# A change to a kernel

A Trainium2 kernel in raw Bass. Each change is traced through the code before it is run; then its result is given, and at the end why.

## The inputs

From the reference program:

~~~python
D_MODEL = 1024
BATCH = 1
SEQ = 512
DEPTH = 2
GLA_HEADS = 4
GLA_DK = 64
GLA_DV = 128
GLA_GATE_RANK = 16
GLA_GATE_TAU = 16.0
GLA_CHUNK = 64
ATT_HEADS = 8
ATT_HD = 64
DILATED_BRANCHES = ((128, 1), (512, 4), (2048, 16))
GLA_QK_W = GLA_HEADS * GLA_DK
GLA_V_W = GLA_HEADS * GLA_DV
ATT_W = ATT_HEADS * ATT_HD
AB_IN_W = 2 * GLA_QK_W + 2 * GLA_V_W + GLA_GATE_RANK + 3 * ATT_W
AB_OUT_W = GLA_V_W + ATT_W
D_RNN = 1024
RNN_BLOCKS = 8
RNN_BLOCK_W = D_RNN // RNN_BLOCKS
CONV_W = 4
LRU_C = 8.0
PEER_HEADS = 8
PEER_NKEYS = 128
PEER_EXPERTS = PEER_NKEYS * PEER_NKEYS
PEER_DQ = 256
PEER_TOPK = 16
PEER_BLOCK = 128
NORM_EPS = 1e-6
N_EVEN = (DEPTH + 1) // 2
N_ODD = DEPTH // 2
kernel_name = "hybrid_gla_dilated_rglru_peer"
_drawn_inputs = setup_inputs
def setup_inputs(seed: int = 0) -> dict:
    key = jax.random.key(seed)
    ks = jax.random.split(key, 24)
    nrm = jax.random.normal
    D = D_MODEL
    lru_u = jax.random.uniform(ks[14], (N_ODD, D_RNN), minval=0.9, maxval=0.999)
    lru_a = lru_u ** (1.0 / LRU_C)
    return {
        "x": nrm(ks[0], (BATCH, SEQ, D), jnp.float32),
        "mix_norm": 1.0 + 0.02 * nrm(ks[1], (DEPTH, D)),
        "ffn_norm": 1.0 + 0.02 * nrm(ks[2], (DEPTH, D)),
        "ab_w_in": nrm(ks[3], (N_EVEN, D, AB_IN_W)) * D ** -0.5,
        "gla_w_alpha": nrm(ks[4], (N_EVEN, GLA_GATE_RANK, GLA_QK_W)) * GLA_GATE_RANK ** -0.5,
        "gla_b_alpha": 0.1 * nrm(ks[5], (N_EVEN, GLA_QK_W)),
        "gla_head_gain": 1.0 + 0.02 * nrm(ks[6], (N_EVEN, GLA_V_W)),
        "ab_w_out": nrm(ks[7], (N_EVEN, AB_OUT_W, D)) * AB_OUT_W ** -0.5,
        "c_w_in": nrm(ks[8], (N_ODD, D, 2 * D_RNN)) * D ** -0.5,
        "c_conv_w": nrm(ks[9], (N_ODD, CONV_W, D_RNN)) * CONV_W ** -0.5,
        "c_conv_b": 0.02 * nrm(ks[10], (N_ODD, D_RNN)),
        "c_w_rgate": nrm(ks[11], (N_ODD, RNN_BLOCKS, RNN_BLOCK_W, RNN_BLOCK_W)) * RNN_BLOCK_W ** -0.5,
        "c_b_rgate": 0.02 * nrm(ks[12], (N_ODD, D_RNN)),
        "c_w_igate": nrm(ks[13], (N_ODD, RNN_BLOCKS, RNN_BLOCK_W, RNN_BLOCK_W)) * RNN_BLOCK_W ** -0.5,
        "c_b_igate": 0.02 * nrm(ks[15], (N_ODD, D_RNN)),
        "c_lambda": jnp.log(lru_a) - jnp.log1p(-lru_a),
        "c_w_out": nrm(ks[16], (N_ODD, D_RNN, D)) * D_RNN ** -0.5,
        "peer_w_query": nrm(ks[17], (DEPTH, D, PEER_HEADS * PEER_DQ)) * D ** -0.5,
        "peer_sub_keys": nrm(ks[18], (DEPTH, PEER_HEADS, 2, PEER_NKEYS, PEER_DQ // 2)) * (PEER_DQ // 2) ** -0.5,
        "peer_u": nrm(ks[19], (DEPTH, PEER_EXPERTS, D)) * D ** -0.5,
        "peer_v": nrm(ks[20], (DEPTH, PEER_EXPERTS, D)) * (PEER_HEADS * PEER_TOPK) ** -0.5,
        "final_norm": 1.0 + 0.02 * nrm(ks[21], (D,)),
    }
def setup_inputs(seed=0):
    import zlib
    import numpy as np
    out = dict(_drawn_inputs(seed))
    spreads = {}
    factors = {'ffn_norm': 6.536,
     'gla_b_alpha': 2.842,
     'gla_head_gain': 5.704,
     'c_b_rgate': 64.0,
     'c_b_igate': 39.407,
     'final_norm': 7.54}
    for name, (base, spread) in spreads.items():
        noise = np.random.default_rng([zlib.crc32(name.encode()), seed]).standard_normal(out[name].shape)
        drawn = base * np.exp(spread * noise) if base else spread * noise
        out[name] = __import__('jax').numpy.asarray(drawn.astype(out[name].dtype))
    for name, factor in factors.items():
        out[name] = (out[name] * factor).astype(out[name].dtype)
    return out
~~~

## The kernel

This version passes the check below. Parts that the changes do not touch are left out, as marked.

~~~python
import math
from contextlib import ExitStack
import numpy as np
import concourse.bass as bass
from concourse import mybir
F32 = mybir.dt.float32
I32 = mybir.dt.int32
U32 = mybir.dt.uint32
ALU = mybir.AluOpType
ACT = mybir.ActivationFunctionType
AX = mybir.AxisListType
P = 128
D = 1024
KD = D // P
T = 512
NT = T // P
EPS = 1e-6
BC = 256
GH, GDK, GDV, GRANK, GCHUNK = 4, 64, 128, 16, 64
GPAIRS = GH * GDK // P
GV_W = GH * GDV
# ... lines 22 to 24 left out
RT = D // P
CONV = 4
LRU_C = 8.0
PH, PK, NKEYS = 8, 16, 128
HK = PH * PK
# ... lines 30 to 50 left out
    def at(self, name, place, shape, dt=F32):
# ... lines 52 to 61 left out
HALF = T // 2
class Room:
# ... lines 64 to 66 left out
    def part(self, name, first, shape, dt=F32):
        assert first + math.prod(shape[1:]) <= self.words, (name, first, shape)
        return self.s.at(name, self.base + first * 4, shape, dt)
    def sb(self, name, shape, dt=F32):
        first = self.next
        self.next = first + -(-math.prod(shape[1:]) // 8) * 8
        return self.part(name, first, shape, dt)
class Choice:
    PAIRS = PH // 2
    def __init__(self, nc, s, consts, scores, room):
# ... lines 77 to 79 left out
        self.at = room.sb("cand_at", [P, NCAND])
# ... lines 81 to 84 left out
        self.top = room.sb("top", [P, 2 * PH, PK])
        self.topi = room.sb("topi", [P, 2 * PH, PK], U32)
        self.best = room.sb("best", [P, PH, PK])
# ... lines 88 to 90 left out
        self.idi = room.sb("idi", [P, 2, HK], I32)
        self.gate = room.sb("gate", [P, 2, HK])
        self.den = room.sb("den", [P, PH])
        self.tick = room.sb("tick", [P, 1])
        self.links = 0
        self.chain, self.diff, self.exped, self.first, self.chosen, self.gated = (
            s.sem(f"choice_{x}") for x in ("chain", "diff", "exped", "first", "chosen", "gated"))
# ... lines 98 to 109 left out
        for values, copy, best, at in lists:
# ... lines 111 to 115 left out
        for _, copy, best, at in lists:
# ... lines 117 to 122 left out
    def candidates(self, dve, g, ks=range(2)):
        nc, n, of = self.nc, len(ks), slice(ks[0], ks[-1] + 1)
# ... lines 125 to 129 left out
        for src, dst in ((tv, self.cv), (tf, self.ci)):
            for a0, na, nb, at in CAND:
                out = dst[:, of, at:at + na * nb].rearrange("p h (a b) -> p h a b", a=na)
# ... lines 133 to 136 left out
    def greatest(self, dve, g, ks=range(2)):
        of = slice(ks[0], ks[-1] + 1)
        self.best_of(dve, [(self.cv[:, k], self.spare[:, k], self.best[:, 2 * g + k], self.posi[:, k]) for k in ks])
        self.link(dve, self.nc.vector.tensor_copy(self.posf[:, of], self.posi[:, of]))
    def places(self, dve, ks=range(2)):
        at = self.at[:].unsqueeze(1).to_broadcast([P, PK, NCAND])
# ... lines 143 to 151 left out
    def numbers(self, dve, p, g, ks=range(2)):
# ... lines 153 to 158 left out
        if ks[-1] == 0:
            copied.then_inc(self.first, 1)
            return
        copied.then_inc(self.chosen, 1)
        first = self.best[:, heads, 0:1].to_broadcast([P, 2, PK - 1])
        self.link(dve, nc.vector.tensor_tensor(self.best[:, heads, 1:], self.best[:, heads, 1:], first, ALU.subtract))
# ... lines 165 to 190 left out
class Experts:
    def __init__(self, nc, s, choice, A, consts, bank, resid, scale, gain_rows, ring, room):
# ... lines 193 to 195 left out
        self.hid = room.sb("hid", [P, HK])
        self.act_out = room.sb("act_out", [P, HK])
# ... lines 198 to 202 left out
    def pool(self, pool):
        nc = self.nc
        for p in range(2 * NT):
            for k in range(HK):
                n = p * HK + k
                if n == 0:
                    pool.wait_ge(self.choice.first, 1)
# ... lines 210 to 216 left out
    def row_inputs(self, dve, p):
        c = p % NT
        dve.wait_ge(self.gain_in, 16 if p < NT else 48)
        if p:
            dve.wait_ge(self.dotted, p * HK)
# ... lines 222 to 224 left out
    def dot(self, dve, p, k):
        n = p * HK + k
# ... lines 227 to 230 left out
    def activate(self, act, p, k):
        act.wait_ge(self.dotted, p * HK + k + 1)
        self.nc.scalar.activation(self.act_out[:, k:k + 1], self.hid[:, k:k + 1], ACT.Gelu_apprx_tanh).then_inc(self.gelued, 1)
    def place(self, dve, p, k):
        n = p * HK + k
# ... lines 236 to 242 left out
    def add(self, dve, p):
        dve.wait_ge(self.v_done, (p + 1) * HK)
# ... lines 245 to 247 left out
    def add_halves(self, dve):
        dve.wait_ge(self.half_done, 1)
        for a in range(2):
            if a:
                dve.wait_ge(self.v_done, 2 * NT * HK)
            half = self.resid[:, NT - 1, a * T:(a + 1) * T]
            self.nc.vector.tensor_tensor(half, self.ps[:, 4 + a], half, ALU.add).then_inc(self.half_added, 1)
    def sum_rows(self, pe, p, k):
        n = p * HK + k
# ... lines 257 to 260 left out
        for a in range(D // wide):
            at = a * wide
            last = self.nc.tensor.matmul(self.ps[:, 4 + at // T, at % T:at % T + wide], self.diagonal[:, n % DIAGS],
                                         self.ring[n % self.bufs][:, D + at:D + at + wide], start=k == 0, stop=k == HK - 1 and at % T + wide == T)
            if n == 2 * NT * HK - 1 and at + wide == T:
                last.then_inc(self.half_done, 1)
        last.then_inc(self.v_done, 1)
class Weights:
    def __init__(self, nc, s, bufs, bank):
        self.nc, self.bufs, self.ps = nc, bufs, bank
        self.count = len(bufs)
        self.used, self.taken = s.sem("w_used"), s.sem("w_taken")
        self.loaded = [s.sem(f"w_loaded{k}") for k in range(self.count)]
    def load(self, sp, b, src):
        if b >= self.count:
            sp.wait_ge(self.used, b - self.count + 1)
        sp.dma_start(self.bufs[b % self.count], src).then_inc(self.loaded[b % self.count], 16)
    PIECES = 2 * KD
    def product(self, pe, b, xT, by_row, pieces=range(PIECES)):
        nc = self.nc
        w = self.bufs[b % self.count].rearrange("p (k c) -> p k c", k=KD)
        for n in pieces:
            a, d = divmod(n, KD)
            out, cols = self.ps[:, b % 2, a * HALF:(a + 1) * HALF], slice(a * P, (a + 1) * P)
            if n == 0:
                pe.wait_ge(self.loaded[b % self.count], 16 * (b // self.count + 1))
# ... lines 287 to 292 left out
            if n == self.PIECES - 1:
# ... lines 294 to 342 left out
class Tail:
    def __init__(self, nc, s, A, layer, out_blocks, firsts, weights, norms, bank, resid, scores, keys, q, rows, xT, choice):
        self.nc, self.layer, self.firsts, self.w, self.norms, self.ps, self.resid = nc, layer, firsts, weights, norms, bank, resid
# ... lines 346 to 354 left out
    def sp_query(self, sp, hf):
        for i in range(PH):
# ... lines 357 to 364 left out
    def act_q(self, act, hf, i):
        b, m = self.firsts[hf] + 4 + i, hf * PH + i
# ... lines 367 to 370 left out
    def act_scores(self, act, hf, i):
        m = hf * PH + i
# ... lines 373 to 387 left out
    def rank_dve(self, dve, hf, i):
        dve.wait_ge(self.s_taken, hf * PH + i + 1)
# ... lines 390 to 392 left out
    def pe_out_piece(self, pe, hf, x, lhsT):
        i, n = divmod(x, self.w.PIECES)
        self.w.product(pe, self.firsts[hf] + i, lhsT, True, (n,))
# ... lines 396 to 404 left out
    def pe_query_piece(self, pe, hf, x, scores_at=7):
        i, n = divmod(x, self.w.PIECES)
# ... lines 407 to 411 left out
    def pe_scores(self, pe, hf, i):
        m = hf * PH + i
# ... lines 414 to 424 left out
class First:
# ... lines 426 to 431 left out
    def __init__(self, nc, s, A, weights, norms, bank, resid, ident, place, own, rows):
        self.nc, self.A, self.w, self.norms, self.ps, self.resid, self.ident = nc, A, weights, norms, bank, resid, ident
# ... lines 434 to 441 left out
        self.av = place("att_v", 8448, [P, NT, AH * AHD])
# ... lines 443 to 458 left out
        self.mixT = own("mixT", 0, [P, KD, HALF])
# ... lines 460 to 476 left out
    def sp_constants(self, sp):
        A = self.A
# ... lines 479 to 495 left out
    def in_piece(self, pe, g, x):
        i, n = divmod(x, self.w.PIECES)
# ... lines 498 to 542 left out
    def gla_out_pe(self, pe, g, t):
# ... lines 544 to 548 left out
        for h in range(GH):
# ... lines 550 to 552 left out
            for c in (2 * t, 2 * t + 1):
                half = GCHUNK * (c % 2)
                last = self.nc.tensor.matmul(self.ps[half:half + GCHUNK, o, cols], self.qd[g][r, m, c * GCHUNK:(c + 1) * GCHUNK],
# ... lines 556 to 565 left out
    def att_pe(self, pe, g, u):
# ... lines 567 to 587 left out
        if u >= 2:
# ... lines 589 to 592 left out
            for k in range(t + 1):
                last = nc.tensor.matmul(self.sums(g), self.pT[:, x % 2, k * P:(k + 1) * P],
                                        self.av[:, k, h * AHD:(h + 1) * AHD], start=k == 0, stop=k == t)
# ... lines 596 to 608 left out
    def in_act(self, act, g, i):
# ... lines 610 to 613 left out
        dst = (self.aq[:, heads] if kind in (0, 3) else self.ak[:, heads, g * HALF:(g + 1) * HALF] if kind in (1, 4) else
               self.av[:, 2 * g:2 * g + 2, cols] if kind in (2, 5) else self.qk[:, 2 * (kind - 6):2 * (kind - 6) + 2] if kind < 8 else
# ... lines 616 to 671 left out
    def mix_turn_act(self, act, g):
        for n, k in enumerate((2, 3, 0, 1)):
            act.wait_ge(self.m_turned, 4 * g + n + 1)
            self.nc.scalar.activation(self.mixT[g][:, 2 * k:2 * k + 2], self.ps[:, k].rearrange("p (a t) -> p a t", a=2),
# ... lines 676 to 738 left out
    def gla_scale_dve(self, dve, g):
# ... lines 740 to 742 left out
        for t in range(2):
            of = self.mixed[g][:, t, 0:GV_W].rearrange("p (h v) -> p h v", v=GDV)
            last = nc.vector.tensor_tensor(of, of, self.root[:, t].unsqueeze(2).to_broadcast([P, GH, GDV]), ALU.mult)
# ... lines 746 to 771 left out
class Recurrent:
    IN = 2 * RT // 2
    FIRST = (48, 68)
    def __init__(self, nc, s, A, weights, norms, tail, bank, xT, xb, gb, xc, ig, av, rows, wr, wi, experts):
        self.nc, self.A, self.w, self.norms, self.tail, self.ps, self.xT, self.xb, self.gb, self.xc = nc, A, weights, norms, tail, bank, xT, xb, gb, xc
        self.ig, self.av, self.rg, self.rows, self.wr, self.wi, self.experts = ig, av, gb, rows, wr, wi, experts
        self.cw, self.vec, self.sp8 = s.sb("conv_w", [P, RT, CONV]), s.sb("vec", [P, 4, RT]), s.sb("sp8", [P, 8, RT])
        self.hc = s.sb("h_carry", [P, RT])
        self.hx = s.sb("h_first", [P, RT])
# ... lines 781 to 791 left out
    def sp_constants(self, sp):
        A = self.A
# ... lines 794 to 811 left out
    def act_x(self, act, hf, i):
        b = self.FIRST[hf] + i
        act.wait_ge(self.w.used, b + 1)
        if i == 0 and hf:
            act.wait_ge(self.carried, 2)
        self.nc.scalar.activation(self.xb[:, 2 * i:2 * i + 2, CONV - 1:], self.w.result(b), ACT.Copy).then_inc(self.w.taken, 1)
    def act_gate_in(self, act, hf, i):
        b = self.FIRST[hf] + RT // 2 + i
        act.wait_ge(self.w.used, b + 1)
        if i == 0:
            act.wait_ge(self.bent, (hf + 1) * RT)
        self.nc.scalar.activation(self.gb[hf][:, 2 * i:2 * i + 2], self.w.result(b), ACT.Gelu_apprx_tanh).then_inc(self.w.taken, 1)
    def gate_act(self, act, hf, g):
        nc = self.nc
        act.wait_ge(self.g_done, hf * RT + g + 1)
        nc.scalar.activation(self.rg[hf][:, g], self.ps[:, 2 + g % 2, 0:HALF], ACT.Sigmoid, bias=self.vec[:, 1, g:g + 1])
        nc.scalar.activation(self.ig[hf][:, g], self.ps[:, 2 + g % 2, HALF:], ACT.Sigmoid, bias=self.vec[:, 2, g:g + 1]).then_inc(self.gated, 1)
    def decays_act(self, act, hf):
        nc = self.nc
        act.wait_ge(self.sp_there, 1)
        act.wait_ge(self.gated, (hf + 1) * RT)
        for g in range(RT):
            nc.scalar.activation(self.av[:, g], self.rg[hf][:, g], ACT.Exp, scale=self.sp8[:, 6, g:g + 1]).then_inc(self.exps, 1)
        act.wait_ge(self.exps, (hf + 1) * RT)
        if hf == 0:
            act.wait_ge(self.carried, 2)
        nc.scalar.activation(self.xb[:, :, CONV - 1:], self.av[:], ACT.Square).then_inc(self.a_squared, 1)
    def tangents_act(self, act, hf, h):
        M, x = RT // 2, 2 * hf + h
        if x:
            act.wait_ge(self.mid_read, x)
        for g in range(M):
            self.nc.scalar.activation(self.mid[:, g], self.rg[hf][:, M * h + g], ACT.Tanh, scale=self.sp8[:, 7, M * h + g:M * h + g + 1]).then_inc(self.bent, 1)
    def roots_act(self, act, hf, h):
        M, x = RT // 2, 2 * hf + h
        act.wait_ge(self.q_there, x + 1)
        self.nc.scalar.activation(self.mid, self.xb[:, M * h:M * h + M, CONV - 1:], ACT.Sqrt).then_inc(self.q_rooted, 1)
    def conv_dve(self, dve, hf, h, k):
        nc, x, cw, M = self.nc, self.xb, self.cw, RT // 2
        last = CONV - 1
        if h == 0 and k == 0:
            if hf == 0:
                nc.vector.memset(x[:, :, 0:last], 0.0).then_inc(self.carried, 1)
            dve.wait_ge(self.carried, hf + 1)
        if k == 0:
            dve.wait_ge(self.w.taken, self.FIRST[hf] + M // 2 * (h + 1))
            if h:
                dve.wait_ge(self.conved, hf * RT + M)
        for g in range(M * h, M * h + M):
            mid, tap, part = self.mid[:, g - M * h], x[:, g, last - k:last - k + HALF], cw[:, g, last - k:CONV - k]
            if k == 0:
                ins = nc.vector.tensor_scalar(mid, tap, part, self.vec[:, 0, g:g + 1], ALU.mult, ALU.add)
            elif k < 3:
                ins = nc.vector.scalar_tensor_tensor(mid, tap, part, mid, ALU.mult, ALU.add)
            else:
                nc.vector.scalar_tensor_tensor(self.xc[:, g], tap, part, mid, ALU.mult, ALU.add).then_inc(self.conved, 1)
        if k < 3:
            self.link(dve, ins)
        if hf == 0 and h == 1 and k == 3:
            dve.wait_ge(self.conved, RT)
            nc.vector.tensor_copy(x[:, :, 0:last], x[:, :, HALF:HALF + last]).then_inc(self.carried, 1)
    def bend_dve(self, dve, hf, h):
        nc, M, x = self.nc, RT // 2, 2 * hf + h
        g = slice(M * h, M * h + M)
        q, xc = self.xb[:, g, CONV - 1:], self.xc[:, g]
        dve.wait_ge(self.a_squared, hf + 1)
        dve.wait_ge(self.bent, M * (x + 1))
        nc.vector.scalar_tensor_tensor(q, q, 1.0, self.mid, ALU.add, ALU.mult).then_inc(self.q_there, 1)
        self.link(dve, nc.vector.tensor_tensor(xc, xc, self.ig[hf][:, g], ALU.mult))
    def root_dve(self, dve, hf, h):
        M, x = RT // 2, 2 * hf + h
        xc = self.xc[:, M * h:M * h + M]
        dve.wait_ge(self.q_rooted, x + 1)
        self.nc.vector.tensor_tensor(xc, xc, self.mid, ALU.mult).then_inc(self.mid_read, 1)
    def scan_dve(self, dve, hf):
        nc = self.nc
        dve.wait_ge(self.mid_read, 2 * hf + 2)
        if hf:
            self.link(dve, nc.vector.tensor_tensor(self.hx[:], self.av[:, :, 0], self.hc[:], ALU.mult))
            self.link(dve, nc.vector.tensor_tensor(self.xc[:, :, 0], self.xc[:, :, 0], self.hx[:], ALU.add))
        for g in range(RT):
            ins = nc.vector.tensor_tensor_scan(self.ig[hf][:, g], self.av[:, g], self.xc[:, g], 0.0, ALU.mult, ALU.add)
# ... lines 894 to 896 left out
    def y_dve(self, dve, hf):
        dve.wait_ge(self.w.taken, self.FIRST[hf] + self.IN)
        self.nc.vector.tensor_tensor(self.av[:], self.gb[hf][:], self.ig[hf][:], ALU.mult).then_inc(self.y_there, 1)
# ... lines 900 to 917 left out
    def turn_pe(self, pe, hf):
        pe.wait_ge(self.w.taken, self.FIRST[hf])
        if hf:
            pe.wait_ge(self.tail.s_taken, hf * PH)
        self.norms.turn(pe, 4 + 2 * hf, self.rows)
    def x_piece(self, pe, hf, x):
        i, n = divmod(x, self.w.PIECES)
# ... lines 925 to 927 left out
    def gate_piece(self, pe, hf, x):
        i, n = divmod(x, self.w.PIECES)
        self.w.product(pe, self.FIRST[hf] + RT // 2 + i, self.xT, False, (n,))
    def gates_pe(self, pe, hf, g):
        nc = self.nc
        if g == 0:
            pe.wait_ge(self.conved, (hf + 1) * RT)
        if g >= 2:
            pe.wait_ge(self.gated, hf * RT + g - 1)
        elif g == 0:
            pe.wait_ge(self.norms.x_there, KD * (5 + 2 * hf))
        nc.tensor.matmul(self.ps[:, 2 + g % 2, 0:HALF], self.wr[:, g], self.xc[:, g], start=True, stop=True)
        nc.tensor.matmul(self.ps[:, 2 + g % 2, HALF:], self.wi[:, g], self.xc[:, g], start=True, stop=True).then_inc(self.g_done, 1)
# ... lines 941 to 966 left out
                                      accum_out=self.halves[:, a:a + 1]).then_inc(self.squared, 1)
    def last_mean_dve(self, dve):
        dve.wait_ge(self.squared, NT + 1)
        self.nc.vector.scalar_tensor_tensor(self.ms[:, NT - 1:NT], self.halves[:, 0:1], EPS, self.halves[:, 1:2], ALU.add,
                                            ALU.add).then_inc(self.mean, 1)
    def last_dve(self, dve):
        nc, c = self.nc, NT - 1
        dve.wait_ge(self.rooted, NT)
        nc.vector.reciprocal(self.rs[:, c:c + 1], self.root[:, c:c + 1]).then_inc(self.scaled, 1)
        dve.wait_ge(self.scaled, NT)
        for a in range(2):
            cols = slice(a * T, (a + 1) * T)
            nc.vector.scalar_tensor_tensor(self.rows[:, c, cols], self.resid[:, c, cols], self.rs[:, c:c + 1], self.gain[:, cols], ALU.mult,
                                           ALU.mult).then_inc(self.there, 1)
    def squares_act(self, act, c):
        act.wait_ge(self.experts.added, NT + c + 1)
        self.nc.scalar.activation(self.rows[:, c], self.resid[:, c], ACT.Square, accum_out=self.ss[:, c:c + 1]).then_inc(self.squared, 1)
    def root_act(self, act, c):
        act.wait_ge(self.mean, c + 1)
        self.nc.scalar.activation(self.root[:, c:c + 1], self.ms[:, c:c + 1], ACT.Sqrt).then_inc(self.rooted, 1)
    def mean_dve(self, dve, c):
        dve.wait_ge(self.squared, c + 1)
        self.nc.vector.tensor_scalar(self.ms[:, c:c + 1], self.ss[:, c:c + 1], 1.0 / D, EPS, ALU.mult, ALU.add).then_inc(self.mean, 1)
    def dve(self, dve, c):
        nc = self.nc
        dve.wait_ge(self.rooted, c + 1)
        nc.vector.reciprocal(self.rs[:, c:c + 1], self.root[:, c:c + 1]).then_inc(self.scaled, 1)
        dve.wait_ge(self.scaled, c + 1)
        nc.vector.scalar_tensor_tensor(self.rows[:, c], self.resid[:, c], self.rs[:, c:c + 1], self.gain, ALU.mult,
                                       ALU.mult).then_inc(self.there, 1)
PAIR_AT = {1: (97, 118, 140, 172), 2: (93, 104, 120, 134), 3: (18, 66, 130, 150), 4: (65, 81, 97, 113)}
HEAD_AT = {1: (97, 100, 118, 121, 140, 143, 172, 175), 2: (91, 97, 102, 108, 118, 124, 132, 138),
# ... lines 999 to 1013 stand in the diff
    with Scope(nc, "main") as s:
        resid = s.sb("resid", [P, NT, D])
        gains = s.sb("gains", [P, 4, KD])
        ident = s.sb("ident", [P, P])
        iota = s.sb("iota", [P, P])
        consts = {"ident": ident, "iota": iota}
        bank = s.ps("bank", [P, 8, T])
        room = Room(nc, s, ROOM)
        part = room.part
        scores = part("scores", 0, [P, NT, 2 * PH, NKEYS])
        place = lambda name, at, shape, dt=F32: part(name, 8192 + at, shape, dt)
        own = lambda name, at, shape: [part(f"{name}{k}", 4096 * k + at, shape) for k in range(2)]
        room.next = 8192 + 16520
        wbuf = room.sb("w_block", [P, 2, KD * BC])
        choice = Choice(nc, s, consts, scores, room)
        gain0 = room.sb("gain0", [P, D])
        weights = Weights(nc, s, [wbuf[:, k] for k in range(2)], bank)
        norms = Norms(nc, s, resid, gains, ident, bank)
        ring = room.sb("ring", [P, BUFS, 2 * D])
        mix0 = First(nc, s, A, weights, norms, bank, resid, ident, place, own, ring[:, 0].rearrange("p (t d) -> p t d", t=2))
        keys = place("keys", 12800, [P, 2 * PH * NKEYS])
        tail0 = Tail(nc, s, A, 0, A["w_out0"], (12, 36), weights, norms, bank, resid, scores, keys, place("q0", 4096, [P, 2, 2, HALF]),
                     place("rows0", 0, [P, 2, D]), place("xT_query0", 2048, [P, KD, HALF]), choice)
        xb, xc = place("branch_x", 0, [P, RT, CONV - 1 + HALF]), place("conv", 2080, [P, RT, HALF])
        xT, av = place("xT1", 4128, [P, KD, HALF]), place("a_gate", 6176, [P, RT, HALF])
        wr, wi = place("w_rgate", 8224, [P, RT, P]), place("w_igate", 9248, [P, RT, P])
        rows1 = place("rows1", 2080, [P, 2, D])
        tail1 = Tail(nc, s, A, 1, A["w_c_out"], (56, 76), weights, norms, bank, resid, scores, keys, place("q1", 10272, [P, 2, 2, HALF]),
                     rows1, xT, choice)
        gain_rows = [gain0[:], place("gain1", 11296, [P, D])[:], place("gain2", 14848, [P, D])[:]]
        scale = lambda p: norms.rs[:, p // 2 * 2 + 1, p % 2:p % 2 + 1]
        experts = Experts(nc, s, choice, A, consts, bank, resid, scale, gain_rows, [ring[:, k] for k in range(BUFS)], room)
        mix1 = Recurrent(nc, s, A, weights, norms, tail1, bank, xT, xb, own("gate_x", 0, [P, RT, HALF]), xc, own("i_gate", 2048, [P, RT, HALF]),
                         av, rows1, wr, wi, experts)
# ... lines 1048 to 1050 left out
        tails = {1: (tail0, 1), 3: (tail1, 0), 5: (tail1, 1)}
        block = s.block()
        @block.sync
        def _(sp):
# ... lines 1055 to 1080 left out
            sp.wait_ge(tail0.s_done, 2 * PH)
            mix1.sp_constants(sp)
# ... lines 1083 to 1085 left out
            for hf in range(2):
                for i in range(mix1.IN):
                    mix1.sp_in(sp, hf, i)
# ... lines 1089 to 1096 left out
        def _(act):
# ... lines 1098 to 1105 left out
            for n in range(mix0.IN * weights.PIECES):
                if n % weights.PIECES == weights.PIECES - 1:
                    mix0.in_act(act, 0, n // weights.PIECES)
# ... lines 1109 to 1142 left out
            for p in range(2 * NT):
                hf = 0 if p < NT else 1
                for k in range(HK):
                    experts.activate(act, p, k)
                    for q, at in sights(p, k):
                        if at - 16 in PAIR_AT[q]:
                            choice.exponentials(act, q, PAIR_AT[q].index(at - 16))
                    if p == 0:
                        if k in (20, 37, 52):
                            choice.exponentials(act, 0, k // 16)
                        for i in range(4, PH):
                            if k == ends(p, 0, i - 4) + 3:
                                tail0.act_q(act, 0, i)
                        for i in range(3, PH):
                            if k == ends(p, 0, i - 4) + 7:
                                tail0.act_scores(act, 0, i)
                        if k == 46:
                            mix0.rank_act(act, 1)
                        if k == 50:
                            mix0.gla_logs_act(act, 1)
                        if k == 57:
                            mix0.gla_decays_act(act, 1)
                        if k == 70:
                            mix0.gla_rows_act(act, 1)
                        if k in (78, 82):
                            mix0.gla_out_act(act, 1, (k - 78) // 4)
                        if k == 86:
                            mix0.gla_silu_act(act, 1, 0)
                            mix0.gla_silu_act(act, 1, 1)
                        if k == 88:
                            mix0.gla_root_act(act, 1)
                    for i in range(mix0.IN):
                        if p * HK + k == ends(0, IN_AT, i) + 3:
                            mix0.in_act(act, 1, i)
                    if p == 1:
                        u = (k - ATT_AT - 4) // 2
                        if k % 2 == 0 and 0 <= u < 2 * AH:
                            mix0.att_exp_act(act, 1, u)
                        if k % 2 == 0 and 0 < u <= 2 * AH:
# ... lines 1182 to 1225 stand in the diff
                        if k in (14, 24, 34):
                            final.root_act(act, k // 10 - 1)
            final.sqrt_act(act)
            final.last_squares_act(act)
            final.root_act(act, NT - 1)
        @block.vector
        def _(dve):
            final.start_dve(dve)
            mix0.start_dve(dve)
            norms.mean_dve(dve, 0)
            norms.scale_dve(dve, 0)
            dve.wait_ge(mix0.consts, mix0.CONSTS)
            mix0.gla_z_dve(dve, 0)
            mix0.gla_scan_dve(dve, 0)
            for u in range(2 * AH + 2):
                mix0.att_dve(dve, 0, u)
                if u == 13:
                    mix0.gla_keys_dve(dve, 0)
                if u in (15, 16):
                    mix0.gla_mask_dve(dve, 0, u - 15)
            mix0.gla_states_dve(dve, 0)
            mix0.gla_squares_dve(dve, 0)
            mix0.gla_scale_dve(dve, 0)
            for c in range(2):
                mix0.gla_gated_dve(dve, 0, c)
            for i in range(4):
                tail0.out_dve(dve, 0, i)
            for n in (1, 2):
                norms.mean_dve(dve, n)
                norms.scale_dve(dve, n)
            dve.wait_ge(loaded[1], 32)
            choice.positions()
            experts.row_inputs(dve, 0)
# ... lines 1259 to 1266 left out
            for p in range(2 * NT):
# ... lines 1268 to 1270 left out
                for k in range(HK):
# ... lines 1272 to 1276 left out
                    elif p:
                        experts.place(dve, p - 1, HK - 1)
                    for q, at in sights(p, k):
                        for i in range(PH):
                            if at == HEAD_AT[q][i]:
                                if q % 2:
                                    choice.head(dve, q % NT, i)
                                else:
                                    tail, half = tails[q - 1]
                                    tail.rank_dve(dve, half, i)
                        for g in range(choice.PAIRS):
                            choice.step(dve, q, g, at - PAIR_AT[q][g])
                    if p == 0:
                        if k in (5, 9, 17, 25, 33, 41):
                            tail0.rank_dve(dve, 0, k // 8 + 2)
                        if k in (11, 27, 43):
                            choice.candidates(dve, k // 16 + 1)
                        if k in (13, 29, 45):
                            choice.greatest(dve, k // 16 + 1)
                        if k in (15, 31, 47):
                            choice.places(dve)
                        if k in (17, 34, 49):
                            choice.picked(dve)
                        if k in (19, 36, 51):
                            choice.numbers(dve, 0, k // 17)
                        if k in (23, 40, 54):
                            choice.gates(dve, 0, k // 18)
                        if k == 49:
                            mix0.gla_z_dve(dve, 1)
                        if k == 53:
                            mix0.gla_scan_dve(dve, 1)
                        if k == 60:
                            mix0.gla_keys_dve(dve, 1)
                        if k in (63, 67):
                            mix0.gla_mask_dve(dve, 1, (k - 63) // 4)
                        if k == 74:
                            mix0.gla_states_dve(dve, 1)
                        if k == 85:
                            mix0.gla_squares_dve(dve, 1)
                        if k == 90:
                            mix0.gla_scale_dve(dve, 1)
                        if k in (92, 94):
                            mix0.gla_gated_dve(dve, 1, (k - 92) // 2)
                    if p == 1:
# ... lines 1321 to 1353 stand in the diff
                            final.mean_dve(dve, k // 10 - 1)
                        if k in (17, 27, 37):
                            final.dve(dve, k // 10 - 1)
            experts.place(dve, 2 * NT - 1, HK - 1)
            experts.add_halves(dve)
            final.last_mean_dve(dve)
            final.last_dve(dve)
        @block.tensor
        def _(pe):
            pe.wait_ge(loaded[0], 32)
            mix0.turn_pe(pe, 0)
            for n in range(mix0.IN * weights.PIECES):
                mix0.in_piece(pe, 0, n)
                if n == 31:
                    mix0.rank_pe(pe, 0)
                if n == 36:
                    mix0.z_pe(pe, 0)
                if n % 6 == 2 and 0 <= n // 6 - 8 < 2 * AH + 2:
                    mix0.att_pe(pe, 0, n // 6 - 8)
                if n == 140:
                    mix0.gla_scores_pe(pe, 0, 0)
                    mix0.gla_turn_pe(pe, 0)
                if n == 148:
                    mix0.gla_scores_pe(pe, 0, 1)
                if n == 163:
                    mix0.gla_kv_pe(pe, 0)
                if n in (169, 174):
                    mix0.gla_out_pe(pe, 0, n // 174)
            mix0.mix_turn_pe(pe, 0)
            mix0.out_wait_pe(pe, 0)
            for i in range(4):
                tail0.pe_out(pe, 0, i, mix0.mixT[0])
                if i:
                    tail0.pe_turn(pe, 0, i - 1)
            tail0.pe_turn(pe, 0, 3)
            for x in range(4 * weights.PIECES):
                tail0.pe_query_piece(pe, 0, x, 3)
            pe.wait_ge(tail0.s_taken, 3)
            pe.wait_ge(weights.taken, tail0.firsts[0] + 8)
            mix0.turn_pe(pe, 1)
            for p in range(2 * NT):
                hf = 0 if p < NT else 1
                for k in range(HK):
                    experts.sum_rows(pe, p, k)
                    if p == 0:
                        if k == 0:
                            pe.wait_ge(norms.x_there, KD * 3)
                        for x in paced(p, k, 0, 4 * weights.PIECES):
                            tail0.pe_query_piece(pe, 0, 4 * weights.PIECES + x)
                        if k == 35:
                            tail0.pe_scores(pe, 0, PH - 1)
                        for x in paced(p, k, IN_AT, mix0.IN * weights.PIECES):
                            mix0.in_piece(pe, 1, x)
                        if k == 42:
                            pe.wait_ge(tail0.s_taken, PH)
                            mix0.rank_pe(pe, 1)
                        if k == 45:
                            mix0.z_pe(pe, 1)
                        if k in (59, 63):
                            mix0.gla_scores_pe(pe, 1, (k - 59) // 4)
                        if k == 66:
                            mix0.gla_turn_pe(pe, 1)
                        if k == 70:
                            mix0.gla_kv_pe(pe, 1)
                        if k in (74, 78):
                            mix0.gla_out_pe(pe, 1, (k - 74) // 4)
                    if p == 1:
                        u = (k - ATT_AT) // 2
                        if k % 2 == 0 and 0 <= u < 2 * AH + 2:
                            mix0.att_pe(pe, 1, u)
                        if k == OUT_AT[p] - 4:
# ... lines 1425 to 1454 stand in the diff
    from concourse.bass_utils import run_bass_kernel_spmd
    x = {k: np.asarray(v) for k, v in inputs.items()}
    def blocks(w, starts, width=BC):
        return np.ascontiguousarray(np.stack([w[:, c:c + width].reshape(KD, P, width).transpose(1, 0, 2).reshape(P, KD * width)
                                              for c in starts]))
    def columns(v):
        return np.ascontiguousarray(v.reshape(-1, P).T)
    qk, vw, aw = GH * GDK, GV_W, AH * AHD
    at_gv, at_gg, at_glr = 2 * qk, 2 * qk + vw, 2 * qk + 2 * vw
    at_aq = at_glr + GRANK
    at_ak, at_av = at_aq + aw, at_aq + 2 * aw
    w_in = x["ab_w_in"][0]
    wide = range(0, D, BC)
    delta = (T - P) + np.arange(P)[:, None] - np.arange(T)[None, :]
    count = np.zeros(delta.shape)
    for window, dil in BRANCHES:
        count += (delta >= 0) & (delta % dil == 0) & (delta <= window)
    slopes = 2.0 ** (-8.0 * np.arange(1, AH + 1) / AH)
    with np.errstate(divide="ignore"):
        penalty = np.where(count > 0, np.log(np.maximum(count, 1)), -1e30)
    att_bias = (math.sqrt(AHD) * (penalty[:, None, :] - slopes[None, :, None] * delta[:, None, :])).astype(np.float32)
    j, i = np.arange(P)[:, None], np.arange(P)[None, :]
    causal = np.tile(((j <= i) & (j // GCHUNK == i // GCHUNK)).astype(np.int32), (1, GH))
    arrays = {
        "x": x["x"].reshape(T, D),
        "gains": np.stack([columns(x[n][k]) for n in ("mix_norm", "ffn_norm") for k in range(2)], axis=1),
        "ident": np.eye(P, dtype=np.float32),
        "iota": np.arange(P, dtype=np.float32),
        "scan_mask": (np.arange(HALF) % GCHUNK != 0).astype(np.float32),
        "causal": causal,
        "att_bias": att_bias.transpose(1, 0, 2),
        "w_glr": w_in[:, at_glr:at_glr + GRANK].reshape(KD, P, GRANK).transpose(1, 0, 2),
        "w_ab": blocks(w_in, [at_aq, at_ak, at_av, at_aq + BC, at_ak + BC, at_av + BC, 0, qk, at_gv, at_gv + BC, at_gg, at_gg + BC]),
# ... lines 1488 to 1492 left out
        "conv_w": x["c_conv_w"][0].reshape(CONV, RT, P).transpose(2, 1, 0),
# ... lines 1494 to 1500 left out
        "w_query": np.stack([blocks(x["peer_w_query"][k], range(0, 2 * PH * P, BC)) for k in range(2)]),
        "keysT": x["peer_sub_keys"].transpose(0, 4, 1, 2, 3).reshape(2, P, 2 * PH * NKEYS),
# ... lines 1503 to 1509 left out
    for name, a in arrays.items():
        feed[f"in_{name}"] = np.ascontiguousarray(a)
        A[name] = nc.dram_tensor(f"in_{name}", a.shape, mybir.dt.from_np(a.dtype), kind="ExternalInput").ap()
# ... lines 1513 to 1516 left out
~~~

## The check

Each version is built for the chip and then run in the instruction-level simulator with its race detector on. The run must end, and the outputs must be finite and agree with the reference within bounds. A version can fail by a data race, a semaphore race, a deadlock, NaN or inf, wrong values, a read of memory that it has not written, or a refusal by the build. The simulator fills memory that was never written with NaN and refuses most reads of bytes that still belong to an earlier tile.

## Change 1, to the kernel above

~~~diff
--- before.py
+++ after.py
@@ -999,15 +999,24 @@
            3: (18, 21, 66, 69, 130, 133, 150, 153), 4: (61, 69, 77, 85, 93, 101, 109, 117)}
 for _q in (5, 6, 7):
     PAIR_AT[_q], HEAD_AT[_q] = PAIR_AT[_q - 2], HEAD_AT[_q - 2]
+PAIR_AT[2], HEAD_AT[2] = (100, 116, 132, 148), (95, 103, 111, 119, 127, 135, 143, 151)
+PAIR_AT[3], HEAD_AT[3] = (78, 130, 150, 172), (78, 81, 130, 133, 150, 153, 172, 175)
 IN_AT = 32
 ATT_AT = 4
 OUT_AT = {1: 50, 3: 4, 5: 4}
 ASK_AT = {1: 78, 3: 44, 5: 44}
-PACE = {0: 2, 1: 3, 3: 2, 5: 2}
+LATER, ALONG = {2: 18, 4: 0}, {2: 1, 4: 2}
+SHORT = {2: 7, 4: 0}
+GATES_AT, Y_AT = {2: 91, 4: 84}, {2: 127, 4: 123}
+def pace(p, first):
+    return 3 if (p, first) == (1, OUT_AT[1]) else 2
+def spans(p, k):
+    return [(tile, at) for tile, at in ((p, k), (p - 1, k + HK)) if tile in OUT_AT]
 def ends(p, first, b):
-    return first + (Weights.PIECES * (b + 1) - 1) // PACE[p]
+    return first + (Weights.PIECES * (b + 1) - 1) // pace(p, first)
 def paced(p, k, first, count):
-    return range(max(0, PACE[p] * (k - first)), max(0, min(count, PACE[p] * (k - first + 1))))
+    n = pace(p, first)
+    return range(max(0, n * (k - first)), max(0, min(count, n * (k - first + 1))))
 def sights(p, k):
     return [(q, at) for q, at in ((p + 1, k), (p, k + HK)) if 0 < q < 2 * NT]
 def trunk(nc, A, out):
@@ -1182,44 +1191,46 @@
                             mix0.att_keep_act(act, 1, u - 1)
                         if k == OUT_AT[p]:
                             mix0.mix_turn_act(act, 1)
-                    if p in tails:
-                        tail, half = tails[p]
+                    for of, at in spans(p, k):
+                        tail, half = tails[of]
                         for i in range(4):
-                            if k == ends(p, OUT_AT[p], i) + (7 if p == 1 else 9):
+                            if at == ends(of, OUT_AT[of], i) + (7 if of == 1 else 9):
                                 tail.act_gains(act, half, i)
-                        if k == ASK_AT[p] + 2:
+                        if at == ASK_AT[of] + 2:
                             tail.act_squares(act, half)
-                        if k == ASK_AT[p] + 6:
+                        if at == ASK_AT[of] + 6:
                             norms.root_mean(act, tail.n(half))
                         for i in range(PH):
-                            if k == ends(p, ASK_AT[p], i) + (3 if p == 1 else 4):
+                            if at == ends(of, ASK_AT[of], i) + 4:
                                 tail.act_q(act, half, i)
-                            if k == ends(p, ASK_AT[p], i) + (7 if p == 1 else 8):
+                            if at == ends(of, ASK_AT[of], i) + 8:
                                 tail.act_scores(act, half, i)
                     if p in (2, 4):
-                        if k == 4:
+                        j = k - LATER[p]
+                        if j == 4:
                             mix1.act_squares(act, hf)
-                        if k == 5 and p == 2:
+                        if j == 5 and p == 2:
                             mix1.softplus_act(act)
-                        if k == 7:
+                        if j == 7:
                             norms.root_mean(act, p + 2)
-                        if k == 9:
+                        if j == 9:
                             norms.rows_scaled(act, p + 2, rows1)
-                        if k in (12, 13, 14, 15):
-                            for d in (2 * (k - 12), 2 * (k - 12) + 1):
+                        if j in (12, 13, 14, 15):
+                            for d in (2 * (j - 12), 2 * (j - 12) + 1):
                                 norms.gain(act, p + 2, xT, d, d // 2)
-                        if k in (24, 32, 40, 48):
-                            mix1.act_x(act, hf, (k - 24) // 8)
-                        if k % 2 == 0 and 0 <= (k - 62) // 2 < RT:
-                            mix1.gate_act(act, hf, (k - 62) // 2)
-                        if k == 78:
+                        if j in (24, 32, 40, 48):
+                            mix1.act_x(act, hf, (j - 24) // 8)
+                        if j % ALONG[p] == 0 and 0 <= (j - 62) // ALONG[p] < RT:
+                            mix1.gate_act(act, hf, (j - 62) // ALONG[p])
+                        j += SHORT[p]
+                        if j == 78:
                             mix1.decays_act(act, hf)
-                        if k in (80, 91):
-                            mix1.tangents_act(act, hf, k // 91)
-                        if k in (86, 95):
-                            mix1.roots_act(act, hf, k // 95)
-                        if k in (96, 104, 112, 120):
-                            mix1.act_gate_in(act, hf, (k - 96) // 8)
+                        if j in (80, 91):
+                            mix1.tangents_act(act, hf, j // 91)
+                        if j in (86, 95):
+                            mix1.roots_act(act, hf, j // 95)
+                        if (k - GATES_AT[p]) % 8 == 4 and 0 <= (k - GATES_AT[p] - 12) // 8 < 4:
+                            mix1.act_gate_in(act, hf, (k - GATES_AT[p] - 12) // 8)
                     if p == 2 * NT - 1:
                         if k in (10, 20, 30):
                             final.squares_act(act, k // 10 - 1)
@@ -1321,33 +1332,35 @@
                         u = (k - ATT_AT - 4) // 2
                         if k % 2 == 0 and 0 <= u < 2 * AH + 2:
                             mix0.att_dve(dve, 1, u)
-                    if p in tails:
-                        tail, half = tails[p]
+                    for of, at in spans(p, k):
+                        tail, half = tails[of]
                         for i in range(4):
-                            if k == ends(p, OUT_AT[p], i) + (3 if p == 1 else 5):
+                            if at == ends(of, OUT_AT[of], i) + (3 if of == 1 else 5):
                                 tail.out_dve(dve, half, i)
-                        if k == ASK_AT[p] + 4:
+                        if at == ASK_AT[of] + 4:
                             norms.mean_dve(dve, tail.n(half))
-                        if k == ASK_AT[p] + 8:
+                        if at == ASK_AT[of] + 8:
                             norms.scale_dve(dve, tail.n(half))
                     if p in (2, 4):
-                        if k == 6:
+                        j = k - LATER[p]
+                        if j == 6:
                             norms.mean_dve(dve, p + 2)
-                        if k == 8:
+                        if j == 8:
                             norms.scale_dve(dve, p + 2)
-                        if k == 12 and p == 2:
+                        if j == 12 and p == 2:
                             mix1.softplus_dve(dve)
-                        if k in (36, 38, 40, 42):
-                            mix1.conv_dve(dve, hf, 0, (k - 36) // 2)
-                        if k in (50, 52, 54, 56):
-                            mix1.conv_dve(dve, hf, 1, (k - 50) // 2)
-                        if k in (84, 94):
-                            mix1.bend_dve(dve, hf, k // 94)
-                        if k in (90, 98):
-                            mix1.root_dve(dve, hf, k // 98)
-                        if k == 101:
+                        if j in (36, 38, 40, 42):
+                            mix1.conv_dve(dve, hf, 0, (j - 36) // 2)
+                        if j in (50, 52, 54, 56):
+                            mix1.conv_dve(dve, hf, 1, (j - 50) // 2)
+                        j += SHORT[p]
+                        if j in (84, 94):
+                            mix1.bend_dve(dve, hf, j // 94)
+                        if j in (90, 98):
+                            mix1.root_dve(dve, hf, j // 98)
+                        if j == 101:
                             mix1.scan_dve(dve, hf)
-                        if k == 123:
+                        if k == Y_AT[p]:
                             mix1.y_dve(dve, hf)
                     if p == 2 * NT - 1:
                         if k in (12, 22, 32):
@@ -1425,30 +1438,31 @@
                             mix0.mix_turn_pe(pe, 1)
                         if k == OUT_AT[p]:
                             mix0.out_wait_pe(pe, 1)
-                    if p in tails:
-                        tail, half = tails[p]
-                        if k == 4 and p > 1:
+                    for of, at in spans(p, k):
+                        tail, half = tails[of]
+                        if at == 4 and of > 1:
                             pe.wait_ge(mix1.y_there, half + 1)
                             pe.wait_ge(mix1.gated, (half + 1) * RT)
-                        for x in paced(p, k, OUT_AT[p], 4 * weights.PIECES):
-                            tail.pe_out_piece(pe, half, x, av if p > 1 else mix0.mixT[1])
+                        for x in paced(of, at, OUT_AT[of], 4 * weights.PIECES):
+                            tail.pe_out_piece(pe, half, x, av if of > 1 else mix0.mixT[1])
                         for i in range(4):
-                            if k == ends(p, OUT_AT[p], i) + (3 if p == 1 else 4):
+                            if at == ends(of, OUT_AT[of], i) + (3 if of == 1 else 4):
                                 tail.pe_turn(pe, half, i)
-                        for x in paced(p, k, ASK_AT[p], PH * weights.PIECES):
+                        for x in paced(of, at, ASK_AT[of], PH * weights.PIECES):
                             tail.pe_query_piece(pe, half, x)
-                        if k == ends(p, ASK_AT[p], PH - 1) + (3 if p == 1 else 4):
+                        if at == ends(of, ASK_AT[of], PH - 1) + 4:
                             tail.pe_scores(pe, half, PH - 1)
                     if p in (2, 4):
-                        if k == 8:
+                        j = k - LATER[p]
+                        if j == 8:
                             mix1.turn_pe(pe, hf)
-                        if 14 <= k < 46:
-                            for x in (2 * k - 28, 2 * k - 27):
+                        if 14 <= j < 46:
+                            for x in (2 * j - 28, 2 * j - 27):
                                 mix1.x_piece(pe, hf, x)
-                        if k % 2 == 0 and 0 <= (k - 58) // 2 < RT:
-                            mix1.gates_pe(pe, hf, (k - 58) // 2)
-                        if 84 <= k < 116:
-                            for x in (2 * k - 168, 2 * k - 167):
+                        if j % ALONG[p] == 0 and 0 <= (j - 58) // ALONG[p] < RT:
+                            mix1.gates_pe(pe, hf, (j - 58) // ALONG[p])
+                        if GATES_AT[p] <= k < GATES_AT[p] + 32:
+                            for x in (2 * (k - GATES_AT[p]), 2 * (k - GATES_AT[p]) + 1):
                                 mix1.gate_piece(pe, hf, x)
 def kernel(**inputs):
     import concourse.bacc as bacc
~~~

### Trace

1. The hunks in order.
- Tables: `PAIR_AT[2]`, `HEAD_AT[2]`, `PAIR_AT[3]`, `HEAD_AT[3]` change after the copying loop. `PACE` becomes `pace(p, first)`. `LATER`, `ALONG`, `SHORT`, `GATES_AT`, `Y_AT` and `spans` are new.
- ACT: tail work follows `spans`. Recurrent work uses `j = k - LATER[p]`, then `j += SHORT[p]`. It touches banks 0 to 3 and semaphores such as w_used, w_taken, gated, bent and q_rooted.
- DVE: the same shifts for `out_dve`, the norms, conv, bend, root and scan; `y_dve` moves to `Y_AT`.
- PE: the same for out, turn, query, scores, x, gates and gate pieces.
- No allocation, shape or operand changes.

2. Which tables change? The loop `for _q in (5, 6, 7)` runs before the overrides, so entries 5 and 7 keep the old (18,66,130,150) and 6 keeps 4's. For p=4, LATER=0, SHORT=0, ALONG=2 and GATES_AT=84. Then `(k-84)%8==4` with `(k-96)//8` in 0..3 gives 96, 104, 112, 120, and Y_AT is 123. Tile 4 is unchanged. For tiles 3 and 5, pace is 2 and the offsets are 4 and 8, as before.

3. Does `spans` lose or repeat pieces? For p=1 `paced(1,at,78,128)` gives two pieces per step, at=78..141. Steps 78..127 issue pieces 0..99. In p=2, k=0..13 maps to at=128..141 and issues 100..127. Output pieces keep pace 3, from k=50 to 71 plus one trip's remainder (64 pieces), and `ends` gives 55, 60, 65, 71. The spill of tiles 3 and 5 ends at 107+8=115, so nothing is repeated in tiles 4 and 6. Every `of` is a key of `tails`.

4. Tail 0, half 1. `ends(1,78,i)` = 85+8i. act_q is at 89+8i, act_scores at 93+8i and rank at 95+8i. For i=0 these are 89, 93, 95; for i=5 they are 129, 133, 135, or tile 2, k=1, 5, 7; for i=7 they are k=17, 21, 23. The PE block i+2 begins at 94+8i, after the act_q that takes block i. `rank_dve` waits `s_taken` of 8+i+1, raised two trips earlier. This spacing equals tile 3's (51, 55, 59, 61).

5. Can the tile boundary close a cycle? `add` waits `v_done` of (p+1)*HK, and `sum_rows(1,127)` is issued before that trip's query pieces. PE block 6 starts at 126 and needs block 4, taken at ACT 121: no wait there on tile 2. The score matmul for i=5 needs q from ACT at (2,1). Its piece inside `pe_query_piece` is left out. The printed last score sits at end+4, or 145, level with act_q. A score before trip 128 would wait over the boundary, but no printed line places one there.

6. Do shared bytes still separate? xT_query0 is 2048..4096 and rows1 is 2080..4128. The last query piece is at k=13; act_q 7 at k=17 waits for it, and ACT first touches mix1's norm at j=4, k=22. q0 is 4096..5120 and xT1 4128..6176; act_scores at k=21 depends on the last score matmul, and `norms.gain` starts at k=30. branch_x is 0..2072 against rows0, and is written from k=42. Closed by ACT's order behind PE's completion.

7. SP waits `tail0.s_done` of 16 before `mix1.sp_constants`. That count now arrives near (2,17). `softplus_act` is at k=23, and its wait comes after every instruction that raises the count. The x pieces start at k=32. The keys cannot be overwritten early, and no cycle appears.

8. Weight blocks must be consumed in order: 12 to 47 belong to earlier work, and firsts[1]+4+8=48=FIRST[0]. Query block 47 ends at (2,13); x pieces run k=32..63 and gate pieces 91..122. act_x is at 42, 50, 58, 66; conv starts at 54 and waits two taken blocks (50). The second half at 68 waits all four (66).

9. ALONG=1 is the sharpest change. `gates_pe(g)` is at k=76+g and waits gated g-1, raised by `gate_act(g-2)` at k=80+g-2=78+g. At g=2, PE at 78 waits ACT at 80; at g=7, PE at 83 waits ACT at 85. Is it a deadlock? ACT at k+2 needs `dotted` for k+2. DVE reaches it with place(k+1) or an earlier one, while PE has already issued sum_rows(k). A ring of two slots or more lets row k+2 in. The printed code uses `ring[n % self.bufs]` and `diagonal[:, n % DIAGS]`; the counts BUFS and DIAGS are left out, but even two slots suffice. The g_done that ACT needs, g-1, was raised at PE 74+g. It only stalls.

10. Is there a PSUM collision at the closer spacing? gates_pe(g) writes bank 2+g%2 only after gate_act(g-2) has read it; gate_act(g-1) reads the other bank. The Trainium skill's PSUM page bars two engines from one bank and quadrant at once; the `gated` wait guards that.

11. Recurrent follow-up in tile 2, with j+7 = k-11: decays 89, tangents 91 and 102, bend 95 and 105, roots 97 and 106, root_dve 101 and 109, scan 112. The last gate_act is at 87. Tangent 1 waits `mid_read` 1, raised at DVE 101. The gate inputs are taken at 103, 111, 119, 127. The first writes gb, which is rg, after waiting bent=8, complete from trip 102. PE's gate block 2 starts at 107 and needs block 0 taken at 103. All are ordered.

12. `y_dve` at 127 waits act_gate_in in ACT's trip 127. That trip needs `dotted` for k=127. The dot's line is left out, but the printed `elif p: experts.place(dve, p - 1, HK - 1)` shows placement lagging one, with the expert work ahead of the side work. The last gate piece was at PE 122. y is then complete for tile 3, where PE waits `y_there` at 4.

13. Choice timing. Tile 2's last pair starts at 148, or k=20, and its exponentials are at k=36; tile 3 starts at 78 after all scores. The second head comes 3 trips after the start, within the old 4. Tile 3's pairs 1 to 3 start at k=2, 22, 44 of tile 3, before rows 32, 64, 96. Pair 3's exponentials are at k=60, before tile 4's first at 81. Pair starts are 21 apart there, wider than the old 11 (93, 104). idi and gate alternate by tile.

14. Scores chunks 2 and 3 are words 4096..8192; gate_x0 and i_gate0 are 0..4096. Tile 3's late choice in tile 3 reads chunk 3, and hf=1 overwrites that only in tile 4. Tile 4's scores overwrite chunks 0 and 1 after y at (2,127), behind `y_there`.

15. No fault is established. The riskiest access is the matmul pair into bank 2+g%2 at one group per trip, closed by `pe.wait_ge(self.gated, hf * RT + g - 1)`. Residual risk lies in the hidden score piece, ring depth and step offsets. The forecast is a pass.

Verdict before the run: it passes the check (chance of passing: 84 in 100).

### Result

The version passed the check. It also gave the right result on a Trainium2 chip.

## Why change 1 passed

A near version deadlocked:

~~~text
DeadlockException: Deadlock detected!
simulate(): machine quiescent with 52 timeline(s) still parked — deadlock:
  core 0 I-11297: parked on SemWait { wait: SyncWait { sync_type: semaphore, id: 166, ant_name: Some("main_e_gelued"), wait_mode: sem_ge_imm, wait_value: Some(359), wait_reg: None }, receive_overhead_ns: 11 }
  core 0 I-1855: parked on SemWait { wait: SyncWait { sync_type: semaphore, id: 168, ant_name: Some("main_e_v_done"), wait_mode: sem_ge_imm, wait_value: Some(359), wait_reg: None }, receive_overhead_ns: 8 }
[cut]
~~~

From that version to this one:

~~~diff
--- before.py
+++ after.py
@@ -1006,6 +1006,7 @@
 OUT_AT = {1: 50, 3: 4, 5: 4}
 ASK_AT = {1: 78, 3: 44, 5: 44}
-LATER = {2: 18, 4: 0}
-GATES_AT = {2: 89, 4: 84}
+LATER, ALONG = {2: 18, 4: 0}, {2: 1, 4: 2}
+SHORT = {2: 7, 4: 0}
+GATES_AT, Y_AT = {2: 91, 4: 84}, {2: 127, 4: 123}
 def pace(p, first):
     return 3 if (p, first) == (1, OUT_AT[1]) else 2
@@ -1220,6 +1221,7 @@
                         if j in (24, 32, 40, 48):
                             mix1.act_x(act, hf, (j - 24) // 8)
-                        if j % 2 == 0 and 0 <= (j - 62) // 2 < RT:
-                            mix1.gate_act(act, hf, (j - 62) // 2)
+                        if j % ALONG[p] == 0 and 0 <= (j - 62) // ALONG[p] < RT:
+                            mix1.gate_act(act, hf, (j - 62) // ALONG[p])
+                        j += SHORT[p]
                         if j == 78:
                             mix1.decays_act(act, hf)
@@ -1352,4 +1354,5 @@
                         if j in (50, 52, 54, 56):
                             mix1.conv_dve(dve, hf, 1, (j - 50) // 2)
+                        j += SHORT[p]
                         if j in (84, 94):
                             mix1.bend_dve(dve, hf, j // 94)
@@ -1358,5 +1361,5 @@
                         if j == 101:
                             mix1.scan_dve(dve, hf)
-                        if k == GATES_AT[p] + 38:
+                        if k == Y_AT[p]:
                             mix1.y_dve(dve, hf)
                     if p == 2 * NT - 1:
@@ -1457,6 +1460,6 @@
                             for x in (2 * j - 28, 2 * j - 27):
                                 mix1.x_piece(pe, hf, x)
-                        if j % 2 == 0 and 0 <= (j - 58) // 2 < RT:
-                            mix1.gates_pe(pe, hf, (j - 58) // 2)
+                        if j % ALONG[p] == 0 and 0 <= (j - 58) // ALONG[p] < RT:
+                            mix1.gates_pe(pe, hf, (j - 58) // ALONG[p])
                         if GATES_AT[p] <= k < GATES_AT[p] + 32:
                             for x in (2 * (k - GATES_AT[p]), 2 * (k - GATES_AT[p]) + 1):
~~~

The fragile order is inside the ACT queue. `act_gate_in` with `i == 0` waits `self.bent` at 8 because its output `gb` is also `rg`. Only `tangents_act` raises `bent`, four per half.

In the near version tile 2 ran the second tangents at j = 91, k = 109. `GATES_AT` of 89 put the first `act_gate_in` at k = 101. ACT then waited at 4 for four increments of its own, eight trips later. The message fits: "main_e_gelued" parked at 359 = 2*128 + 103, the count `activate(2, 102)` raises, and ACT had stopped after `activate(2, 101)`. The wait on "main_e_v_done" at 359 is likely a consequence. ACT's own wait is not in the printed part.

Now `j += SHORT[p]` puts the second tangents at k = 102, and `GATES_AT` of 91 puts the first gate input at 103, one trip later. The shift also holds on DVE: tangents half 1 waits `mid_read` 1, which `root_dve` raises at 101. `ALONG` of 1 ends `gate_act` at 87, before `decays_act` at 89 waits `gated` 8. The rule comes from the code: an in-order queue cannot pass a wait whose increment stands later in the same queue. The chip run was also right.

The trace in hindsight. Step 11 decided it: "after waiting bent=8, complete from trip 102", with the first gate input at 103. Step 15 ranked the matmul pair as riskiest; the near version broke at the `bent` wait instead, which step 11 had already closed. Step 13 is false in "Pair starts are 21 apart there": starts 78, 130, 150, 172 are 52, 20 and 22 apart. All still exceed the old 11. Steps 5, 7, 9 and 12 rested in part on left-out lines: the score piece, the `s_done` increments, the ring and diagonal waits, and the dot. The pass settles those doubts for this schedule.

To carry over. When side work is moved among the trips of an unrolled schedule, list for each moved wait the trip and queue of its last increment. If both are on one in-order engine, the increment must come first, and whatever that increment itself waits on must still be raised early enough, moving with it where it would otherwise come too late.
